# Row-kurtosis kernel: re-split load pieces, re-batched statistics with a per-partition finish, a split last group, and PE warm-up matmuls

A Trainium2 kernel in Tile, reviewed for correctness before it was run.

## The reference

~~~python
import numpy as np
def setup_inputs():
    rows, cols = 1024, 8192
    return {"x": np.random.randn(rows, cols).astype(np.float32)}
def reference(x: np.ndarray) -> np.ndarray:
    mean = np.mean(x, axis=-1, keepdims=True)
    std = np.std(x, axis=-1, keepdims=True)
    z = (x - mean) / (std + 1e-8)
    return (np.mean(z ** 4, axis=-1) - 3).astype(np.float32)
import numpy as _np_drawn
_drawn = setup_inputs
def setup_inputs():
    _np_drawn.random.seed(19975280)
    return _drawn()
~~~

## The kernel before

This version passed the check below.

~~~python
from contextlib import ExitStack
import concourse.bass as bass
import concourse.tile as tile
from concourse import bass_utils, mybir
from concourse._compat import with_exitstack
f32 = mybir.dt.float32
bf16 = mybir.dt.bfloat16
AO = mybir.AluOpType
AF = mybir.ActivationFunctionType
P = 128
GROUPS = [
    (8, [1024], 0),
    (8, [1024], 0),
    (4, [2048], 0),
    (2, [2048, 2048], 512),
    (2, [2048, 2048], 512),
    (2, [2048, 2048], 512),
    (2, [2048, 2048], 512),
    (2, [2048, 2048], 512),
    (2, [2048, 2048], 512),
    (2, [2048, 2048], 512),
    (2, [2048, 2048], 512),
    (2, [2048, 2048], 512),
    (2, [2048, 2048], 512),
    (2, [1536, 1536, 1024], 512),
    (2, [1536, 1536, 1024], 512),
    (2, [1536, 1536, 1024], 512),
    (2, [1536, 1536, 1024], 512),
    (2, [1536, 1280, 768, 512], 2816),
]
BATCHES = [[0, 1], [2], [3, 4, 5, 6, 7, 8, 9, 10, 11, 12, 13, 14], [15, 16, 17]]
SLOT_W = 4096
SLOTS = 12
@with_exitstack
def kernel_body(
    ctx: ExitStack,
    tc: tile.TileContext,
    x: bass.AP,
    out: bass.AP,
):
    nc = tc.nc
    n_rows, n_cols = x.shape
    neg_inv_n = -1.0 / float(n_cols)
    AX = mybir.AxisListType.X
    NG = len(GROUPS)
    L = NG - 1
    KS = [g[0] for g in GROUPS]
    ROWS = [sum(P // k for k in KS[:i]) for i in range(NG + 1)]
    assert ROWS[-1] == n_rows
    xpool = ctx.enter_context(tc.tile_pool(name="xpool", bufs=SLOTS))
    const = ctx.enter_context(tc.tile_pool(name="const", bufs=1))
    small = ctx.enter_context(tc.tile_pool(name="small", bufs=4))
    fin = ctx.enter_context(tc.tile_pool(name="fin", bufs=3))
    psum = ctx.enter_context(tc.tile_pool(name="psum", bufs=2, space=bass.MemoryType.PSUM))
    psfin = ctx.enter_context(tc.tile_pool(name="psfin", bufs=1, space=bass.MemoryType.PSUM))
    ctx.enter_context(tc.manual_schedule())
    warm = const.tile([P, 1], f32, name="warm")
    nc.vector.memset(warm, 0.0)
    nc.scalar.activation(out=warm, in_=warm, func=AF.Square)
    blk = {}
    def block_matrix(k):
        r = P // k
        b = const.tile([P, P], f32, name=f"blk{k}")
        v = b.rearrange("p (r k) -> p r k", k=k)
        nc.gpsimd.memset(b, neg_inv_n)
        nc.gpsimd.affine_select(
            out=v, in_=v, pattern=[[-k, r], [0, k]], base=0,
            channel_multiplier=1, compare_op=AO.is_ge, fill=0.0)
        nc.gpsimd.affine_select(
            out=v, in_=v, pattern=[[k, r], [0, k]], base=k - 1,
            channel_multiplier=-1, compare_op=AO.is_ge, fill=0.0)
        blk[k] = b
    for k in dict.fromkeys(k for k in KS if k > 2):
        block_matrix(k)
    ident = const.tile([P, P], f32, name="ident")
    nc.gpsimd.memset(ident, 1.0)
    nc.gpsimd.affine_select(
        out=ident, in_=ident, pattern=[[-1, P]], base=0,
        channel_multiplier=1, compare_op=AO.is_equal, fill=0.0)
    negcol = const.tile([P, 1], f32, name="negcol")
    nc.gpsimd.memset(negcol, neg_inv_n)
    block_matrix(2)
    junk = const.tile([P, 1024], bf16, name="junk")
    where = {}
    for b in BATCHES:
        n = len(b)
        sa = const.tile([P, 2 * n], f32, name=f"sa{b[0]}")
        sd = const.tile([P, n], f32, name=f"sd{b[0]}")
        nc.gpsimd.memset(sa, 0.0)
        for j, i in enumerate(b):
            where[i] = (j, n, sa, sd)
    xts = {}
    sums = {}
    nmus = {}
    def load(i):
        k, pieces, _ = GROUPS[i]
        w = n_cols // k
        assert sum(pieces) == w
        xt = xpool.tile([P, SLOT_W], f32, name="xt")
        xts[i] = xt[:, :w]
        src = x[ROWS[i]:ROWS[i + 1], :].rearrange("r (k w) -> (r k) w", k=k)
        c = 0
        for w in pieces:
            nc.sync.dma_start(out=xt[:, c:c + w], in_=src[:, c:c + w])
            c += w
    def row_sums(i):
        k = KS[i]
        xt = xts[i]
        w = n_cols // k
        if k == 2:
            tps = psum.tile([P, P], f32, name="tps")
            for c in range(0, w, P):
                nc.tensor.matmul(tps, lhsT=xt[:, c:c + P], rhs=ident,
                                 start=c == 0, stop=c == w - P, is_transpose=True)
            red = small.tile([P, P], f32, name="red")
            nc.vector.tensor_reduce(
                out=red.rearrange("p (r k) -> p r k", k=k),
                in_=tps.rearrange("p (r k) -> p r k", k=k).unsqueeze(2).to_broadcast(
                    [P, P // k, k, k]),
                op=AO.add, axis=AX)
            sums[i] = (red, negcol)
        else:
            part = small.tile([P, 1], f32, name="part")
            nc.vector.tensor_tensor_reduce(
                out=junk[:, :w // 2], in0=xt[:, :w // 2], in1=xt[:, w // 2:], scale=1.0, scalar=0.0,
                op0=AO.add, op1=AO.add, accum_out=part)
            sums[i] = (blk[k], part)
    def mean(i):
        mps = psum.tile([P, 1], f32, name="mps")
        lhs, rhs = sums[i]
        nc.tensor.matmul(mps, lhsT=lhs, rhs=rhs, start=True, stop=True)
        nmu = small.tile([P, 1], f32, name="nmu")
        nc.scalar.copy(nmu, mps)
        nmus[i] = nmu
    def square(i):
        j, n, sa, sd = where[i]
        nc.scalar.activation(out=xts[i], in_=xts[i], func=AF.Square, bias=nmus[i],
                             accum_out=sa[:, j:j + 1])
    def fourth_act(i):
        j, n, sa, sd = where[i]
        c = GROUPS[i][2]
        if c > 0:
            nc.scalar.activation(out=xts[i][:, :c], in_=xts[i][:, :c], func=AF.Square,
                                 accum_out=sa[:, n + j:n + j + 1])
    def fourth_dve(i):
        j, n, sa, sd = where[i]
        t = xts[i][:, GROUPS[i][2]:]
        nc.vector.tensor_tensor_reduce(
            out=t, in0=t, in1=t, scale=1.0, scalar=0.0,
            op0=AO.mult, op1=AO.add, accum_out=sd[:, j:j + 1])
    def finish(b):
        j, n, sa, sd = where[b[0]]
        k = KS[b[0]]
        r = P // k
        sel = blk[k].rearrange("p (r k) -> p r k", k=k)[:, :, 0]
        p2 = psfin.tile([n, r], f32, name="p2")
        nc.tensor.matmul(p2, lhsT=sa[:, 0:n], rhs=sel, start=True, stop=True)
        rec = fin.tile([n, r], f32, name="rec")
        nc.vector.reciprocal(rec, p2)
        yield
        rec2 = fin.tile([n, r], f32, name="rec2")
        nc.vector.scalar_tensor_tensor(
            out=rec2, in0=rec, scalar=-1.0, in1=rec, op0=AO.mult, op1=AO.mult)
        yield
        p4 = psfin.tile([n, r], f32, name="p4")
        nc.tensor.matmul(p4, lhsT=sa[:, n:2 * n], rhs=sel, start=True, stop=False)
        nc.tensor.matmul(p4, lhsT=sd, rhs=sel, start=False, stop=True)
        kr = fin.tile([n, r], f32, name="kr")
        nc.vector.tensor_mul(kr, p4, rec2)
        nc.vector.tensor_scalar_add(kr, kr, -3.0)
        dst = out[ROWS[b[0]]:ROWS[b[-1] + 1]].rearrange("(g r) -> g r", r=r)
        nc.sync.dma_start(out=dst, in_=kr)
    for i in range(NG):
        load(i)
    waiting = []
    for i in range(NG):
        row_sums(i)
        mean(i)
        square(i)
        if waiting and i < L:
            next(waiting[0], None)
        if i >= 1:
            fourth_dve(i - 1)
            for b in BATCHES:
                if b[-1] == i - 1 and i < L:
                    waiting.append(finish(b))
        if i < L:
            fourth_act(i)
        if waiting and i < L and next(waiting[0], "done") == "done":
            waiting.pop(0)
    for f in waiting:
        list(f)
    tail = [finish(b) for b in BATCHES if b[-1] >= L - 1]
    for f in tail:
        next(f)
        next(f)
    fourth_act(L)
    fourth_dve(L)
    for f in tail:
        list(f)
_INS = ['x']
_OUTS = [((1024,), 'float32')]
def kernel(**inputs):
    import numpy as _np
    import concourse.bacc as _bacc
    import concourse.tile as _tile
    from concourse import mybir as _mybir
    from concourse.bass_utils import run_bass_kernel_spmd as _run
    nc = _bacc.Bacc("TRN2", target_bir_lowering=False, num_devices=1)
    arrays, args = {}, []
    for name in _INS:
        a = _np.ascontiguousarray(inputs[name])
        if a.dtype.kind in "iu":
            a = a.astype(_np.int64)
        arrays[f"in_{name}_dram"] = a
        args.append(nc.dram_tensor(f"in_{name}_dram", a.shape, _mybir.dt.from_np(a.dtype), kind="ExternalInput").ap())
    for i, (shape, dtype) in enumerate(_OUTS):
        dt = _mybir.dt.from_np(_np.dtype(dtype))
        args.append(nc.dram_tensor(f"out_{i}_dram", shape, dt, kind="ExternalOutput").ap())
    with _tile.TileContext(nc) as tc:
        kernel_body(tc, *args)
    r = _run(nc, [arrays], core_ids=[0])
    got = tuple(r.results[0][f"out_{i}_dram"] for i in range(len(_OUTS)))
    return got[0]
~~~

## The change

The change shortens the tail after the last load. The last group's mean combines PE transposes for the first pieces with a DVE add for the last piece, and its square and fourth-power passes are split so that ACT and DVE work side by side. The finish now computes the factor -1/var² on every partition and scales the fourth-power sums before one selecting matmul, so most of it can run before the last sums arrive. Finishing steps are pinned to fixed trips, and a few matmuls on zeros keep the PE busy early on.

~~~diff
--- before.py
+++ after.py
@@ -13,25 +13,27 @@
     (8, [1024], 0),
     (4, [2048], 0),
     (2, [2048, 2048], 512),
     (2, [2048, 2048], 512),
-    (2, [2048, 2048], 512),
-    (2, [2048, 2048], 512),
-    (2, [2048, 2048], 512),
-    (2, [2048, 2048], 512),
-    (2, [2048, 2048], 512),
-    (2, [2048, 2048], 512),
-    (2, [2048, 2048], 512),
-    (2, [2048, 2048], 512),
-    (2, [1536, 1536, 1024], 512),
-    (2, [1536, 1536, 1024], 512),
-    (2, [1536, 1536, 1024], 512),
-    (2, [1536, 1536, 1024], 512),
-    (2, [1536, 1280, 768, 512], 2816),
+    (2, [2304, 1792], 512),
+    (2, [2304, 1792], 512),
+    (2, [2304, 1792], 512),
+    (2, [2304, 1792], 512),
+    (2, [2304, 1792], 512),
+    (2, [2304, 1792], 512),
+    (2, [2304, 1792], 512),
+    (2, [2304, 1792], 512),
+    (2, [1536, 1536, 1024], 512),
+    (2, [1536, 1536, 1024], 512),
+    (2, [1536, 1536, 1024], 512),
+    (2, [1536, 1536, 1024], 512),
+    (2, [1536, 1280, 768, 512], 1792),
 ]
-BATCHES = [[0, 1], [2], [3, 4, 5, 6, 7, 8, 9, 10, 11, 12, 13, 14], [15, 16, 17]]
+BATCHES = [[0, 1], [2], [3, 4, 5, 6, 7, 8, 9, 10, 11, 12], [13, 14, 15, 16, 17]]
 SLOT_W = 4096
 SLOTS = 12
+MIXED = [17]
+HALVES = 2
 @with_exitstack
 def kernel_body(
     ctx: ExitStack,
     tc: tile.TileContext,
@@ -49,15 +51,15 @@
     assert ROWS[-1] == n_rows
     xpool = ctx.enter_context(tc.tile_pool(name="xpool", bufs=SLOTS))
     const = ctx.enter_context(tc.tile_pool(name="const", bufs=1))
     small = ctx.enter_context(tc.tile_pool(name="small", bufs=4))
-    fin = ctx.enter_context(tc.tile_pool(name="fin", bufs=3))
+    fin = ctx.enter_context(tc.tile_pool(name="fin", bufs=4))
     psum = ctx.enter_context(tc.tile_pool(name="psum", bufs=2, space=bass.MemoryType.PSUM))
     psfin = ctx.enter_context(tc.tile_pool(name="psfin", bufs=1, space=bass.MemoryType.PSUM))
     ctx.enter_context(tc.manual_schedule())
-    warm = const.tile([P, 1], f32, name="warm")
-    nc.vector.memset(warm, 0.0)
-    nc.scalar.activation(out=warm, in_=warm, func=AF.Square)
+    zeros = const.tile([P, 256], f32, name="zeros")
+    nc.vector.memset(zeros, 0.0)
+    nc.scalar.activation(out=zeros[:, :1], in_=zeros[:, :1], func=AF.Square)
     blk = {}
     def block_matrix(k):
         r = P // k
         b = const.tile([P, P], f32, name=f"blk{k}")
@@ -81,17 +83,18 @@
     nc.gpsimd.memset(negcol, neg_inv_n)
     block_matrix(2)
     junk = const.tile([P, 1024], bf16, name="junk")
     where = {}
+    stats = []
     for b in BATCHES:
-        n = len(b)
-        sa = const.tile([P, 2 * n], f32, name=f"sa{b[0]}")
-        sd = const.tile([P, n], f32, name=f"sd{b[0]}")
-        nc.gpsimd.memset(sa, 0.0)
+        n = len(b) + (b[-1] == L)
+        s2, qa, qd = (const.tile([P, n], f32, name=f"{t}_{b[0]}") for t in ("s2", "qa", "qd"))
+        if any(GROUPS[i][2] == 0 for i in b):
+            nc.gpsimd.memset(qa, 0.0)
+        stats.append((s2, qa, qd))
         for j, i in enumerate(b):
-            where[i] = (j, n, sa, sd)
+            where[i] = (j, s2, qa, qd)
     xts = {}
-    sums = {}
     nmus = {}
     def load(i):
         k, pieces, _ = GROUPS[i]
         w = n_cols // k
@@ -102,103 +105,146 @@
         c = 0
         for w in pieces:
             nc.sync.dma_start(out=xt[:, c:c + w], in_=src[:, c:c + w])
             c += w
-    def row_sums(i):
-        k = KS[i]
-        xt = xts[i]
-        w = n_cols // k
-        if k == 2:
-            tps = psum.tile([P, P], f32, name="tps")
-            for c in range(0, w, P):
-                nc.tensor.matmul(tps, lhsT=xt[:, c:c + P], rhs=ident,
-                                 start=c == 0, stop=c == w - P, is_transpose=True)
-            red = small.tile([P, P], f32, name="red")
-            nc.vector.tensor_reduce(
-                out=red.rearrange("p (r k) -> p r k", k=k),
-                in_=tps.rearrange("p (r k) -> p r k", k=k).unsqueeze(2).to_broadcast(
-                    [P, P // k, k, k]),
-                op=AO.add, axis=AX)
-            sums[i] = (red, negcol)
+    def transposed_sums(i, w):
+        tps = psum.tile([P, P], f32, name="tps")
+        for c in range(0, w, P):
+            nc.tensor.matmul(tps, lhsT=xts[i][:, c:c + P], rhs=ident,
+                             start=c == 0, stop=c == w - P, is_transpose=True)
+        return tps
+    def pair_sums(tps):
+        red = small.tile([P, P], f32, name="red")
+        nc.vector.tensor_reduce(
+            out=red.rearrange("p (r k) -> p r k", k=2),
+            in_=tps.rearrange("p (r k) -> p r k", k=2).unsqueeze(2).to_broadcast(
+                [P, P // 2, 2, 2]),
+            op=AO.add, axis=AX)
+        return red
+    def added_halves(i, c):
+        t = xts[i][:, c:]
+        h = t.shape[1] // 2
+        part = small.tile([P, 1], f32, name="part")
+        nc.vector.tensor_tensor_reduce(
+            out=junk[:, :h], in0=t[:, :h], in1=t[:, h:], scale=1.0, scalar=0.0,
+            op0=AO.add, op1=AO.add, accum_out=part)
+        return part
+    def mean(i):
+        k, pieces, _ = GROUPS[i]
+        mps = psum.tile([P, 1], f32, name="mps")
+        if k > 2:
+            nc.tensor.matmul(mps, lhsT=blk[k], rhs=added_halves(i, 0), start=True, stop=True)
+        elif i in MIXED:
+            c = sum(pieces[:-1])
+            tps = transposed_sums(i, c)
+            part = added_halves(i, c)
+            nc.tensor.matmul(mps, lhsT=pair_sums(tps), rhs=negcol, start=True, stop=False)
+            nc.tensor.matmul(mps, lhsT=blk[k], rhs=part, start=False, stop=True)
         else:
-            part = small.tile([P, 1], f32, name="part")
-            nc.vector.tensor_tensor_reduce(
-                out=junk[:, :w // 2], in0=xt[:, :w // 2], in1=xt[:, w // 2:], scale=1.0, scalar=0.0,
-                op0=AO.add, op1=AO.add, accum_out=part)
-            sums[i] = (blk[k], part)
-    def mean(i):
-        mps = psum.tile([P, 1], f32, name="mps")
-        lhs, rhs = sums[i]
-        nc.tensor.matmul(mps, lhsT=lhs, rhs=rhs, start=True, stop=True)
+            tps = transposed_sums(i, n_cols // k)
+            nc.tensor.matmul(mps, lhsT=pair_sums(tps), rhs=negcol, start=True, stop=True)
         nmu = small.tile([P, 1], f32, name="nmu")
         nc.scalar.copy(nmu, mps)
         nmus[i] = nmu
-    def square(i):
-        j, n, sa, sd = where[i]
-        nc.scalar.activation(out=xts[i], in_=xts[i], func=AF.Square, bias=nmus[i],
-                             accum_out=sa[:, j:j + 1])
-    def fourth_act(i):
-        j, n, sa, sd = where[i]
-        c = GROUPS[i][2]
-        if c > 0:
-            nc.scalar.activation(out=xts[i][:, :c], in_=xts[i][:, :c], func=AF.Square,
-                                 accum_out=sa[:, n + j:n + j + 1])
-    def fourth_dve(i):
-        j, n, sa, sd = where[i]
-        t = xts[i][:, GROUPS[i][2]:]
+    def square(i, c0=0, c1=None, extra=0):
+        j, s2, qa, qd = where[i]
+        t = xts[i][:, c0:c1]
+        nc.scalar.activation(out=t, in_=t, func=AF.Square, bias=nmus[i],
+                             accum_out=s2[:, j + extra:j + extra + 1])
+    def fourth_act(i, c0, c1):
+        j, s2, qa, qd = where[i]
+        if c1 > c0:
+            t = xts[i][:, c0:c1]
+            nc.scalar.activation(out=t, in_=t, func=AF.Square, accum_out=qa[:, j:j + 1])
+    def fourth_dve(i, c0, c1=None, extra=0):
+        j, s2, qa, qd = where[i]
+        t = xts[i][:, c0:c1]
         nc.vector.tensor_tensor_reduce(
             out=t, in0=t, in1=t, scale=1.0, scalar=0.0,
-            op0=AO.mult, op1=AO.add, accum_out=sd[:, j:j + 1])
-    def finish(b):
-        j, n, sa, sd = where[b[0]]
+            op0=AO.mult, op1=AO.add, accum_out=qd[:, j + extra:j + extra + 1])
+    def factor(b):
+        s2 = stats[BATCHES.index(b)][0]
+        n = len(b)
+        k = KS[b[0]]
+        p2 = psfin.tile([P, n], f32, name="p2")
+        if b[-1] == L:
+            nc.tensor.matmul(p2[:, :n - 1], lhsT=blk[k], rhs=s2[:, :n - 1], start=True, stop=True)
+            nc.tensor.matmul(p2[:, n - 1:n], lhsT=blk[k], rhs=s2[:, n - 1:n], start=True, stop=False)
+            nc.tensor.matmul(p2[:, n - 1:n], lhsT=blk[k], rhs=s2[:, n:n + 1], start=False, stop=True)
+        else:
+            nc.tensor.matmul(p2, lhsT=blk[k], rhs=s2, start=True, stop=True)
+        rec = fin.tile([P, n], f32, name="rec")
+        nc.vector.reciprocal(rec, p2)
+        fac = fin.tile([P, n], f32, name="fac")
+        nc.vector.scalar_tensor_tensor(
+            out=fac, in0=rec, scalar=-1.0, in1=rec, op0=AO.mult, op1=AO.mult)
+        return fac
+    def scaled(b, fac, n):
+        s2, qa, qd = stats[BATCHES.index(b)]
+        w4 = fin.tile([P, len(b)], f32, name="w4")
+        nc.vector.tensor_add(w4[:, :n], qa[:, :n], qd[:, :n])
+        nc.vector.tensor_mul(w4[:, :n], w4[:, :n], fac[:, :n])
+        return w4
+    def result(b, terms):
+        n = len(b)
         k = KS[b[0]]
         r = P // k
         sel = blk[k].rearrange("p (r k) -> p r k", k=k)[:, :, 0]
-        p2 = psfin.tile([n, r], f32, name="p2")
-        nc.tensor.matmul(p2, lhsT=sa[:, 0:n], rhs=sel, start=True, stop=True)
-        rec = fin.tile([n, r], f32, name="rec")
-        nc.vector.reciprocal(rec, p2)
-        yield
-        rec2 = fin.tile([n, r], f32, name="rec2")
-        nc.vector.scalar_tensor_tensor(
-            out=rec2, in0=rec, scalar=-1.0, in1=rec, op0=AO.mult, op1=AO.mult)
-        yield
-        p4 = psfin.tile([n, r], f32, name="p4")
-        nc.tensor.matmul(p4, lhsT=sa[:, n:2 * n], rhs=sel, start=True, stop=False)
-        nc.tensor.matmul(p4, lhsT=sd, rhs=sel, start=False, stop=True)
+        pk = psfin.tile([n, r], f32, name="pk")
+        for j, t in enumerate(terms):
+            nc.tensor.matmul(pk, lhsT=t, rhs=sel, start=j == 0, stop=j == len(terms) - 1)
         kr = fin.tile([n, r], f32, name="kr")
-        nc.vector.tensor_mul(kr, p4, rec2)
-        nc.vector.tensor_scalar_add(kr, kr, -3.0)
+        nc.vector.tensor_scalar_add(kr, pk, -3.0)
         dst = out[ROWS[b[0]]:ROWS[b[-1] + 1]].rearrange("(g r) -> g r", r=r)
         nc.sync.dma_start(out=dst, in_=kr)
+    def finish(b):
+        fac = factor(b)
+        yield
+        w4 = scaled(b, fac, len(b))
+        yield
+        result(b, [w4])
     for i in range(NG):
         load(i)
-    waiting = []
-    for i in range(NG):
-        row_sums(i)
+    STEPS = [(4, 5, 6), (7, 8, 9), (13, 14, 15)]
+    WARM = [3, 1, 4, 3]
+    warm = psfin.tile([P, 256], f32, name="warm")
+    def warm_up(n):
+        for _ in range(n):
+            nc.tensor.matmul(warm, lhsT=zeros[:, :P], rhs=zeros, start=True, stop=True)
+    steps = {at: f for b, ats in zip(BATCHES[:-1], STEPS) for f in [finish(b)] for at in ats}
+    for i in range(L):
+        warm_up(WARM[i] if i < len(WARM) else 0)
+        early = 1 <= i <= 3
+        if early and i > 1:
+            fourth_dve(i - 1, GROUPS[i - 1][2])
         mean(i)
         square(i)
-        if waiting and i < L:
-            next(waiting[0], None)
-        if i >= 1:
-            fourth_dve(i - 1)
-            for b in BATCHES:
-                if b[-1] == i - 1 and i < L:
-                    waiting.append(finish(b))
-        if i < L:
-            fourth_act(i)
-        if waiting and i < L and next(waiting[0], "done") == "done":
-            waiting.pop(0)
-    for f in waiting:
-        list(f)
-    tail = [finish(b) for b in BATCHES if b[-1] >= L - 1]
-    for f in tail:
-        next(f)
-        next(f)
-    fourth_act(L)
-    fourth_dve(L)
-    for f in tail:
-        list(f)
+        if i >= 1 and not (early and i > 1):
+            fourth_dve(i - 1, GROUPS[i - 1][2])
+        if i in steps:
+            next(steps[i], None)
+        fourth_act(i, 0, GROUPS[i][2])
+    k, _, a = GROUPS[L]
+    h = n_cols // k // 2
+    b = BATCHES[-1]
+    n = len(b)
+    s2, qa, qd = stats[-1]
+    mean(L)
+    square(L, h, 2 * h)
+    fourth_dve(L - 1, GROUPS[L - 1][2])
+    square(L, 0, h, extra=1)
+    fourth_dve(L, h, 2 * h)
+    fourth_act(L, 0, a)
+    fac = factor(b)
+    w4 = scaled(b, fac, n - 1)
+    wa = fin.tile([P, n], f32, name="wa")
+    nc.gpsimd.memset(wa, 0.0)
+    nc.scalar.activation(out=wa[:, n - 1:], in_=qa[:, n - 1:n], func=AF.Copy, scale=fac[:, n - 1:])
+    fourth_dve(L, a, h, extra=1)
+    nc.vector.scalar_tensor_tensor(
+        out=w4[:, n - 1:], in0=qd[:, n:], scalar=qd[:, n - 1:n], in1=fac[:, n - 1:],
+        op0=AO.add, op1=AO.mult)
+    result(b, [wa, w4])
 _INS = ['x']
 _OUTS = [((1024,), 'float32')]
 def kernel(**inputs):
     import numpy as _np
~~~

## The check

The check is the build for the chip, then a run in the instruction-level simulator with its race detector on. The run must end, and the outputs must be finite and agree with the reference within bounds. The ways it can end:

A. it passes
B. a data race: two accesses to the same memory (SBUF, PSUM or DRAM) that nothing orders, a PSUM bank conflict among them
C. a semaphore race: a wait that different increments can meet, or an increment or clear that is not ordered with a wait and can change what the wait sees
D. deadlock or hang: instructions wait on each other for ever, whether the build finds the cycle, the simulator stops, or the run times out
E. NaN or inf turns up in an output or on the way
F. wrong values: finite, but they differ from the reference by more than the check allows
G. a read of memory that was never written or still holds another tile's data, or an access out of bounds
H. the build refuses the kernel: no space, an operand or instruction that the hardware rules do not allow, or a check of the builder such as low-precision accumulation
I. the chip stops the program with an error

## The review, before the run

**Coverage.** `GROUPS` still has 18 entries covering 16+16+32+15·64 = 1024 rows. Every piece list sums to its width: 2304+1792 = 4096 and 1536+1280+768+512 = 4096. The batches cover rows 0–31, 32–63, 64–703 and 704–1023. `STEPS` advances each of the first three generators three times, all before trip 17, so every `result` is emitted. The last batch calls `result` directly.

**Order of the finish steps.** Batch [0,1] starts at trip 4, after `fourth_dve(1)` at trip 2. Batch [2] starts at trip 7, after `fourth_dve(2)` at trip 3. Batch [3..12] calls `factor` at trip 13, after `square(12)`. Its `scaled` runs at trip 14, after `fourth_dve(12)` at trip 13. The `early` condition emits each `fourth_dve(i - 1)` exactly once.

**Uninitialised reads.** The old `memset(sa, 0.0)` is gone for most columns.
- `s2` is written by `accum_out` for every group. The last batch has six columns, and 4 and 5 come from the two halves of `square(L, ...)`.
- `qa` is zeroed for batches [0,1] and [2], whose ACT share is 0. Elsewhere `fourth_act` writes each column that is read. Column 5 of `qa_13` is neither written nor read.
- `qd` columns 4 and 5 are written by the two `fourth_dve(L, ...)` calls before the closing `scalar_tensor_tensor`.
- `accum_out` overwrites: the old `sd` was never cleared and passed on DVE. On ACT the accumulator demonstrably restarts per instruction. That its write-out ignores old destination bytes is assumed, since `sa` was always zeroed.
- `wa` is zeroed whole by GpSimd, then ACT writes column 4. `w4` gets columns 0–3 from `scaled` and column 4 from the closing `scalar_tensor_tensor`.

**PSUM.** `tps` and `mps` take two banks each; `p2`, `pk` and `warm` take one each. That is seven of eight. `warm` is written only by PE and never read.

The last `factor` puts two groups in one `p2` bank. Columns 0–3 finish before column 4 opens with `start=True`. By the Trainium skill's PSUM page, that start clears written-bits across the bank but not data. Nothing accumulates into columns 0–3 again, so their values survive. Column 4 receives both halves.

In the mixed mean, both matmuls into `mps` are consecutive for that bank, and `tps` lives elsewhere.

**Slots.** SBUF: `xpool` takes 192 KiB. The rest is about 5.6 KiB const, 2.3 KiB small and 1.9 KiB fin, under the 16 KiB left of the roughly 208 KiB given on the skill's SBUF page. `fin` has four buffers for four batches, so no finish tile is reused. For its slot, load i+12 waits only for group i. Output DMAs follow all loads on the sync queue, and no compute waits for them. No cycle arises.

**Races.** In the tail, ACT squares columns 0–2047 while DVE handles 2048–4095. Then ACT takes 0–1791 and DVE takes 1792–2047. The ranges are disjoint, and Tile orders each read after its `square`. `wa` crosses GpSimd, ACT and PE through one tracked tile.

**Mathematics.** `p2` = -var on each partition, `fac` = -1/var², and `sel` carries -1/n. So `pk` = ΣS4/(n·var²), with the right sign. In the mixed mean, 3584 = 28·128 columns go through PE and the last 512 through `added_halves`; both terms carry -1/n. All eight-, four- and two-way block matrices are symmetric, so use as `lhsT` is valid.

**Operand legality.** `AF.Copy` with `scale=fac[:, n - 1:]` uses a [P,1] pointer scale, which the skill's ScalarE page allows as an ACTIVATE operand. The new DVE operations read SBUF or one PSUM tensor, all starting at partition 0.

**Least trusted place.** The last batch's hand-split columns deserve the least trust: the shared `p2` bank, the sixth column, and dropping the clear of `s2` and most of `qa`. The column indices close.

Chances: A 88%, B 2%, C 1%, D 2%, E 1%, F 2%, G 2%, H 2%, I 0%.

Forecast: A

## The result

The version passed the check. It also gave the right result on a Trainium2 chip.

## Why

The version passed the simulator check and gave the right result on a chip. The arguments below come from the code; no run with a part left out is shown, so every broken variant named here is not run.

**Shared `p2` bank in the last `factor`.** Columns 0–3 are finished by one matmul with `start=True, stop=True`. Then column 4 opens with `start=True, stop=False` and closes with `start=False, stop=True`, and no other start in that bank comes between. The opening start clears written-bits, not data, so columns 0–3 keep their values. Had column 4 been opened before the matmul for columns 0–3, that matmul's start would, on the chip, have cleared column 4's bit. On the chip, the closing matmul would then have overwritten the first half's sum, giving a finite but wrong variance (not run).

**Mean of the mixed group.** The transposes cover `c = sum(pieces[:-1])` = 3584 columns and `added_halves(i, c)` covers the other 512. The two matmuls into `mps` follow each other with start and stop set for one group. `negcol` and `blk[k]` both carry -1/n, so the terms add on the same scale. `added_halves` writes to `junk`, so the raw data is intact when `square` reads it.

**Split of the last group.** With h = 2048 and a = 1792, ACT takes 0–1791 and DVE takes 1792–2047 and 2048–4095. Each element is raised to the fourth power once, after the `square` of its half. Keeping the old share of 2816 would have let ACT square columns 2048–2815 again after DVE had already raised them in place. It would also have left `fourth_dve(L, a, h, extra=1)` a range whose start exceeds its end (not run).

**Statistics without a clear.** `s2` and `qd` are never cleared, and `qa` is cleared only under `any(GROUPS[i][2] == 0 for i in b)`. Each column read has a writer: `s2` column 5 through `extra=1`, `qd` columns 4 and 5 through the two DVE calls. Column 5 of the last `qa` has no writer, and `qa[:, :n]` and `qa[:, n - 1:n]` stop before it. Unwritten memory is NaN in the simulator, so the finite pass also shows that `accum_out` on ACT did not mix in old destination bytes there.

**Partial columns of `wa` and `w4`.** The memset clears all of `wa` before ACT writes column 4. `scaled(b, fac, n - 1)` fills `w4` columns 0–3, and the closing `scalar_tensor_tensor` fills column 4. Without the memset the matmul on `wa` would have read four unwritten columns (not run).

**Finish steps.** In trip 13 `fourth_dve(12)` is emitted before `next(steps[i], None)`, and `scaled` for batch [3..12] follows in trip 14, so its data exists. Each of the first three batches has exactly three entries in `STEPS`. A missing third entry would have left that batch's `result` unemitted and its output rows unwritten (not run).

**Slots and engine order.** Each finish tag is allocated at most four times and `fin` has four buffers. PSUM uses seven of eight banks. On the tail, DVE's work on columns 2048–4095 reads the output of ACT's first half-square, not of the second, and comes after `fourth_dve(L - 1, ...)` on DVE. The ACT scaling of `wa` waits for `fac`, whose inputs are complete once both half-squares are done. No instruction waits for a later one on its own engine.

The evidence does not settle whether the warm-up matmuls or the shorter tail save time, and no time is given.

## On a chip

A simulator pass alone leaves open whether ACT's `accum_out` on silicon ignores old destination bytes and whether the split ACT and DVE passes stay ordered. The stated chip run gave the right result, so neither did harm in that run. It does not settle the first question, because the bytes that stood in the uncleared tiles before are not known. This rests on the code and the stated result.

## The review in hindsight

The forecast was right. The deciding step was the column count for the last batch: "4 and 5 come from the two halves of `square(L, ...)`", together with "Column 5 of `qa_13` is neither written nor read". That closed the unwritten-read question that the dropped clears had opened. The second was the order inside `p2`: "Columns 0–3 finish before column 4 opens with `start=True`".

One assumption was left open and marked as such: that ACT's accumulator write-out ignores old destination bytes. The code before the change could not prove it, because `sa` was always cleared. The finite result over NaN-filled memory now supports it.

One argument was thin. "No cycle arises" was argued from the loads, the finish buffers and the output DMAs, and the review did not spell out the DVE and ACT queue order on the tail that also bears on it. The conclusion holds.

## What to carry to other kernels

When a change drops clears of statistics tiles, list every column, its writer and its reader, including the extra columns added for split passes and those that nobody reads. When two accumulation groups share a PSUM bank, check that the first is finished before the second's start, since a start clears the written-bits of the whole bank in the quadrants it writes. When in-place work is split between engines, add up the column ranges and confirm that each element is processed exactly once.
